# A change to a kernel

A Trainium2 kernel in raw Bass for eight cores. Each change is traced through the code before it is run; then its result is given, and at the end why.

## The inputs

From the reference program:

~~~python
D_MODEL = 1024
BATCH = 8
SEQ = 4096
DEPTH = 1
D_ATTN = D_MODEL // 2
D_LRU = D_MODEL - D_ATTN
DIFF_HEAD_DIM = 64
N_DIFF_HEADS = D_ATTN // (2 * DIFF_HEAD_DIM)
DIFF_V_DIM = 2 * DIFF_HEAD_DIM
Q_BLOCK = 128
NUM_BUCKETS = 32
MAX_DISTANCE = 128
LRU_BLOCKS = 8
LRU_BLOCK_DIM = D_LRU // LRU_BLOCKS
CONV_WIDTH = 4
LRU_C = 8.0
D_FF = int(math.ceil(D_MODEL * 8 / 3 / 256) * 256)
D_IN = 3 * D_ATTN + 2 * D_LRU
NORM_EPS = 1e-6
def setup_inputs(seed: int = 0) -> dict:
    key = jax.random.key(seed)
    ks = jax.random.split(key, 24)
    f32 = jnp.float32
    def nrm(k, shape, scale):
        return jax.random.normal(k, shape, f32) * scale
    def gain(k, shape):
        return 1.0 + 0.05 * jax.random.normal(k, shape, f32)
    u = jax.random.uniform(ks[13], (DEPTH, 2, D_LRU), f32, 0.9, 0.999)
    a0 = u ** (1.0 / LRU_C)
    lru_lambda = jnp.log(a0) - jnp.log1p(-a0)
    return {
        "x": jax.random.normal(ks[0], (BATCH, SEQ, D_MODEL), f32),
        "attn_norm_g": gain(ks[1], (DEPTH, D_MODEL)),
        "w_in": nrm(ks[2], (DEPTH, D_MODEL, D_IN), D_MODEL ** -0.5),
        "lambda_q1": nrm(ks[3], (DEPTH, DIFF_HEAD_DIM), 0.1),
        "lambda_k1": nrm(ks[4], (DEPTH, DIFF_HEAD_DIM), 0.1),
        "lambda_q2": nrm(ks[5], (DEPTH, DIFF_HEAD_DIM), 0.1),
        "lambda_k2": nrm(ks[6], (DEPTH, DIFF_HEAD_DIM), 0.1),
        "subln_g": gain(ks[7], (DEPTH, DIFF_V_DIM)),
        "rel_bias": nrm(ks[8], (NUM_BUCKETS, N_DIFF_HEADS), 0.5),
        "conv_w": nrm(ks[9], (DEPTH, CONV_WIDTH, D_LRU), CONV_WIDTH ** -0.5),
        "conv_b": nrm(ks[10], (DEPTH, D_LRU), 0.01),
        "w_rg": nrm(ks[11], (DEPTH, 2, LRU_BLOCKS, LRU_BLOCK_DIM, LRU_BLOCK_DIM), LRU_BLOCK_DIM ** -0.5),
        "b_rg": nrm(ks[12], (DEPTH, 2, D_LRU), 0.01),
        "w_ig": nrm(ks[14], (DEPTH, 2, LRU_BLOCKS, LRU_BLOCK_DIM, LRU_BLOCK_DIM), LRU_BLOCK_DIM ** -0.5),
        "b_ig": nrm(ks[15], (DEPTH, 2, D_LRU), 0.01),
        "lru_lambda": lru_lambda,
        "w_out": nrm(ks[16], (DEPTH, D_MODEL, D_MODEL), D_MODEL ** -0.5),
        "ffn_norm_g": gain(ks[17], (DEPTH, D_MODEL)),
        "w_gate": nrm(ks[18], (DEPTH, D_MODEL, D_FF), D_MODEL ** -0.5),
        "w_up": nrm(ks[19], (DEPTH, D_MODEL, D_FF), D_MODEL ** -0.5),
        "w_down": nrm(ks[20], (DEPTH, D_FF, D_MODEL), D_FF ** -0.5),
        "final_norm_g": gain(ks[21], (D_MODEL,)),
    }
~~~

## The kernel

This version passes the check below. Parts that the changes do not touch are left out, as marked.

~~~python
import math
import contextlib
import numpy as np
import ml_dtypes
import concourse.bass as bass
import concourse.mybir as mybir
from concourse.bass_utils import run_bass_kernel_spmd
F32 = mybir.dt.float32
BF16 = mybir.dt.bfloat16
ALU = mybir.AluOpType
AF = mybir.ActivationFunctionType
AXX = mybir.AxisListType.X
P = 128
T = 4096
D = 1024
NT = T // P
TB = 512
NB = T // TB
DC = D // P
D_IN = 2560
D_FF = 2816
FC = D_FF // P
NH = 4
EPS = 1e-6
LAMBDA_INIT = 0.8 - 0.6 * math.exp(-0.3 * 0)
GV_LEN = 1280
STRIP_W = 1153
PC_G1, PC_G2, PC_CW, PC_CB, PC_BR, PC_BI, PC_LL, PC_SG = 0, 8, 16, 32, 36, 44, 52, 60
CC_NLAM, CC_SG, CC_CS, CC_CS2 = 0, 1, 2, 10
UNITS = [(h, qb) for qb in range(NB - 1, -1, -1) for h in range(NH)]
NU = len(UNITS)
NSTEP = NU * NT
NPT = 6
# ... lines 34 to 37 left out
def is_near(g):
    u, kt = divmod(g, NT)
    delta = kt * P - UNITS[u][1] * TB
# ... lines 41 to 44 left out
def close_at(u):
    qb = UNITS[u + 1][1]
    return 1 if qb >= 2 else (7 if qb == 0 else 11)
class Chain:
    def __init__(self, sem):
        self.sem = sem
# ... lines 51 to 57 left out
def dram_tensors(k, nc):
    def din(name, shape, dt=F32):
        return nc.dram_tensor(name, list(shape), dt, kind="ExternalInput").ap()
    def scratch(name, shape, dt=BF16):
        return nc.dram_tensor(name, list(shape), dt, kind="Internal").ap()
    k.x_d = din("x", [T, D])
    k.w_in_d = din("w_in", [D, D_IN])
    k.w_out_d = din("w_out", [D, D])
    k.w_gate_d = din("w_gate", [D, D_FF])
    k.w_up_d = din("w_up", [D, D_FF])
    k.w_down_d = din("w_down", [D_FF, D])
    k.prm_d = din("prm", [P, 64])
    k.lamv_d = din("lamv", [P, 256])
    k.gfin_d = din("gfin", [P, D])
    k.wbd_d = din("wbd", [P, 16, P])
    k.relb_d = din("relb", [32, 4])
    k.oh_d = din("oh", [32, GV_LEN])
    k.ident_d = din("ident", [P, P], BF16)
    k.out_d = nc.dram_tensor("out", [T, D], F32, kind="ExternalOutput").ap()
    k.q_s = scratch("q_s", [P, NH, T])
# ... lines 78 to 81 left out
    k.w_out_b = scratch("w_out_b", [D, D])
    k.w_gate_b = scratch("w_gate_b", [D, D_FF])
    k.w_up_b = scratch("w_up_b", [D, D_FF])
    k.w_down_b = scratch("w_down_b", [D_FF, D])
    k.gv_t = nc.dram_tensor("gv_scr", [NH, GV_LEN], F32, kind="Internal")
# ... lines 87 to 92 left out
def pool_consts(k, pool):
# ... lines 94 to 96 left out
    for what in "XVKG":
        c0 = COLS[what]
        pool.dma_start(out=k.w_in[:, :, c0:c0 + 512], in_=k.w_in_v[:, :, c0:c0 + 512]).then_inc(k.d_win[what], 16)
    pool.dma_start(out=k.wbd[:], in_=k.wbd_d).then_inc(k.d_wbd, 16)
    pool.dma_start(out=k.w_in[:, :, 0:512], in_=k.w_in_v[:, :, 0:512]).then_inc(k.d_win["Q"], 16)
    pool.memset(k.Vt[:, :, :, P:P + 1], 1.0)
def load_x(k, sp, t):
    if t >= XT:
        sp.wait_ge(k.s_nb, t - XT + 1)
    sp.dma_start(out=k.xt[t % XT][:], in_=k.x_d[t * P:(t + 1) * P, :]).then_inc(k.d_xt[t % XT], 16)
def sp_consts(k, sp):
    load_x(k, sp, 0)
    sp.dma_start(out=k.prm[:], in_=k.prm_d).then_inc(k.d_prm, 16)
    sp.dma_start(out=k.ident[:], in_=k.ident_d).then_inc(k.d_prm, 16)
    for t in range(1, 4):
        load_x(k, sp, t)
    sp.dma_start(out=k.lamv, in_=k.lamv_d).then_inc(k.d_lam, 16)
# ... lines 114 to 116 left out
    sp.dma_start(out=k.gv_t.ap(), in_=k.gv_sb).then_inc(k.d_gv, 16)
def gv_cols(n):
    return min(512, GV_LEN - n * 512)
def gv_bank(k, n):
    return k.pj[3][0:NH, :] if n == 2 else k.pzt[0:NH, n, :]
# ... lines 122 to 160 left out
XT = 4
RING = 3
GROUPS = [(w, c) for w, cs in (("X", (0, 1)), ("V", (0, 1)), ("X", (2, 3)), ("V", (2, 3)), ("K", (0, 1, 2, 3)),
                               ("G", (0, 1, 2, 3)), ("Q", (0, 1, 2, 3))) for c in cs]
NG = len(GROUPS)
def group(i, what, c):
    return NG * i + GROUPS.index((what, c))
def bank(k, what, c):
    return k.pj[GROUPS.index((what, c)) % 4]
def width(i):
    return TB + 1 if i == NB - 1 else TB
def first(i):
    return 1 if i == 0 else 0
def tokens(i):
    return slice(i * TB - 1 + first(i), i * TB - 1 + width(i))
# ... lines 176 to 181 stand in the diff
            cols = slice(first(i - 1), width(i - 1))
            for c in range(4):
                m = 4 * (i - 1) + c
                sp.wait_ge(k.s_a, 2 * m + 2)
                sp.dma_start(out=k.a_s[:, c, tokens(i - 1)], in_=k.A[:, m % RING, 1, cols]).then_inc(k.d_as[m % RING], 16)
                sp.wait_ge(k.s_u, m + 1)
# ... lines 188 to 193 stand in the diff
                sp.wait_ge(k.s_gk, 4 * i + c + 1)
                sp.dma_start(out=k.g_s[:, c, blk], in_=k.st[c][:]).then_inc(k.d_st[c], 16)
            for c in range(4):
                if i + 2 < NB:
                    load_x(k, sp, 4 * (i + 2) + c)
                sp.wait_ge(k.s_qk, 4 * i + c + 1)
                sp.dma_start(out=k.q_s[:, c, blk], in_=k.st[c][:]).then_inc(k.d_st[c], 16)
def pool_front(k, pool):
    def gated(m, d):
        W = width(m // 4)
        pool.wait_ge(k.s_ri, 4 * m + 2 * d + 2)
        I = k.I[:, m % 4, d, 0:W]
        pool.tensor_tensor(out=I, in0=I, in1=k.XC[:, m % 4, 0:W], op=ALU.mult).then_inc(k.s_ix, 1)
    for m in range(4 * NB):
# ... lines 208 to 211 left out
def pe_front(k, pe):
    def turn(t):
# ... lines 214 to 216 left out
        for j in range(DC):
            m = pe.transpose(out=k.ptr[t % 2][:, j, :], in_=k.nb[t % 2][:, j * P:(j + 1) * P], identity=k.ident[:])
        m.then_inc(k.s_tr, 1)
    def project(i, what, c, j0=0, n=DC):
# ... lines 221 to 225 left out
        for j in range(j0, j0 + n):
            if what == "V":
                m = pe.matmul(k.pj[g % 4][:], lhsT=nT[:, j, c * P:(c + 1) * P], rhs=k.w_in[:, j, COLS["V"]:COLS["V"] + 512],
                              start=(j == 0), stop=(j == DC - 1))
            else:
                m = pe.matmul(k.pj[g % 4][:], lhsT=k.w_in[:, j, c0:c0 + P], rhs=nT[:, j, :], start=(j == 0), stop=(j == DC - 1))
        if j0 + n == DC:
            m.then_inc(k.s_pj, 1)
    def wait_group(i, what, c):
# ... lines 235 to 237 left out
        elif i:
            wait_kept(k, pe, i - 1, *GROUPS[NG + g - 4])
# ... lines 240 to 243 left out
    def gate(i, r):
# ... lines 245 to 248 left out
        if i < NB - 1:
            if q >= 2:
                pe.wait_ge(k.s_ri, q - 1)
            g = pe.matmul(k.pzt[:, q % 2, :], lhsT=w, rhs=k.XCb[:, c, 0:TB], start=True, stop=True)
        else:
            pe.wait_ge(k.s_ri, max(q - 1, 16 * i))
            pe.matmul(k.pzt[:, 2 * (q % 2), :], lhsT=w, rhs=k.XCb[:, c, 0:TB], start=True, stop=True)
            g = pe.matmul(k.pzt[:, 2 * (q % 2) + 1, 0:1], lhsT=w, rhs=k.XCb[:, c, TB:TB + 1], start=True, stop=True)
        g.then_inc(k.s_g, 1)
# ... lines 258 to 260 left out
    for i in range(NB):
# ... lines 262 to 268 left out
        for j in range(16):
# ... lines 270 to 272 left out
            if i + 1 < NB and j in TURN_AFTER:
                turn(4 * (i + 1) + TURN_AFTER.index(j))
def act_front(k, act):
    own = Chain(k.s_st)
    squared = {}
    def square(t):
        act.wait_ge(k.d_xt[t % XT], 16 * (t // XT + 1))
        if t >= 2:
            act.wait_ge(k.s_tr, t - 1 if t < 4 else 4 * (t // 4))
            act.wait_ge(own.sem, squared[t - 2])
        squared[t] = own.link(act.activation(out=k.nb[t % 2][:], in_=k.xt[t % XT][:], func=AF.Square, accum_out=k.stat[:, t:t + 1]))
    def rstd(t, n):
        act.wait_ge(own.sem, own.n)
        own.link(act.activation(out=k.stat[:, NT + t:NT + t + n], in_=k.stat[:, t:t + n], func=AF.Ln, scale=1.0 / D, bias=EPS))
        act.wait_ge(own.sem, own.n)
        act.activation(out=k.stat[:, 2 * NT + t:2 * NT + t + n], in_=k.stat[:, NT + t:NT + t + n], func=AF.Exp,
                       scale=-0.5).then_inc(k.s_rstd, 1)
    def keep_v(i, c):
        act.wait_ge(k.s_pj, group(i, "V", c) + 1)
        act.copy(out=k.Vt[:, 4 * i + c, :, 0:P], in_=bank(k, "V", c)[:].rearrange("p (h d) -> p h d", h=NH)).then_inc(k.s_vk, 1)
    def keep_g(i, c):
        act.wait_ge(k.s_pj, group(i, "G", c) + 1)
        if i:
            act.wait_ge(k.d_st[c], 32 * i)
        act.activation(out=k.st[c][:], in_=bank(k, "G", c)[:], func=AF.Gelu_apprx_tanh).then_inc(k.s_gk, 1)
    def sigmoid(i, r):
        c, d, typ = r // 4, r % 4 // 2, r % 2
        m, q, W = 4 * i + c, 16 * i + r, width(i)
        act.wait_ge(k.s_g, q + 1)
        if typ == 1 and i:
            act.wait_ge(k.s_u, m - 3)
        if i < NB - 1:
# ... lines 305 to 308 left out
        act.activation(out=(k.I if typ else k.R)[:, c, d, 0:W], in_=z, func=AF.Sigmoid,
                       bias=k.prm[:, pc:pc + 1]).then_inc(k.s_ri, 1)
    def decay(m):
        b, c = divmod(m, 4)
        W = width(b)
        act.wait_ge(k.s_ri, 4 * m + 4)
        if m >= RING:
            act.wait_ge(k.s_car, m - RING + 1)
            act.wait_ge(k.d_as[m % RING], 16 * (m // RING))
            act.wait_ge(k.d_us[m % RING], 16 * (m // RING))
            act.wait_ge(k.d_hs[m % RING], 16 * (m // RING))
        for d in range(2):
            cc = CC_CS + 4 * d + c
            act.activation(out=k.A[:, m % RING, d, 0:W], in_=k.R[:, c, d, 0:W], func=AF.Exp,
                           scale=k.cst[:, cc:cc + 1]).then_inc(k.s_a, 1)
        for d in range(2):
            cc = CC_CS2 + 4 * d + c
            act.activation(out=k.U[:, m % RING, d, 0:W], in_=k.R[:, c, d, 0:W], func=AF.Exp,
                           scale=k.cst[:, cc:cc + 1]).then_inc(k.s_sq, 1)
    def root(m):
        U = k.U[:, m % RING, :, 0:width(m // 4)]
        act.wait_ge(k.s_sq, 2 * (m + 1))
        act.activation(out=U, in_=U, func=AF.Ln, scale=-1.0, bias=1.0).then_inc(k.s_ln, 1)
        act.wait_ge(k.s_ln, m + 1)
        act.activation(out=U, in_=U, func=AF.Exp, scale=0.5).then_inc(k.s_le, 1)
    act_loads(k, act)
    for t in range(4):
# ... lines 336 to 342 stand in the diff
            act.wait_ge(k.s_dve0, DVE_CONSTS)
            act.wait_ge(k.d_gv, 16)
        for c in range(4):
            if i:
                decay(m0 + c)
            if i < NB and c:
                keep_v(i, c)
            if i:
                root(m0 + c)
            if c == 0:
                if i + 1 < NB:
                    square(t0)
                if i < NB:
                    keep_v(i, 0)
        if i + 1 < NB:
            for s in range(1, 4):
                square(t0 + s)
            rstd(t0, 4)
        if i < NB:
            for c in range(4):
# ... lines 363 to 368 stand in the diff
        dve.wait_ge(k.s_rstd, t + 1 if t < 4 else 4 + t // 4)
        if t >= 2:
            dve.wait_ge(k.s_tr, t - 1)
        dve.tensor_scalar(out=k.nb[t % 2][:], in0=k.xt[t % XT][:], scalar1=k.stat[:, 2 * NT + t:2 * NT + t + 1], scalar2=None,
                          op0=ALU.mult).then_inc(k.s_nb, 1)
    def keep_turned(t):
        i, s = divmod(t, 4)
        dve.wait_ge(k.s_tr, t + 1)
        if i >= 2 and s == 0:
            dve.wait_ge(k.s_pj, NG * (i - 1))
        dve.tensor_tensor(out=k.nT[i % 2][:, :, s * P:(s + 1) * P], in0=k.ptr[t % 2][:],
                          in1=k.prm[:, PC_G1:PC_G1 + DC].unsqueeze(2).to_broadcast([P, DC, P]), op=ALU.mult).then_inc(k.s_nT, 1)
    def keep_x(i, c):
# ... lines 382 to 386 left out
        dve.wait_ge(k.s_pj, group(i, "X", c) + 1)
        dve.tensor_copy(out=X[:, 3:TB + 3], in_=bank(k, "X", c)[:]).then_inc(k.s_xev, 1)
    def conv(i, c):
# ... lines 390 to 395 left out
        if i:
            dve.wait_ge(k.s_ix, 2 * (m - 3))
# ... lines 398 to 407 left out
    def cast(i, c):
# ... lines 409 to 411 left out
        if i:
            dve.wait_ge(k.s_g, 4 * (m - 3))
        dve.tensor_copy(out=k.XCb[:, c, 0:W], in_=k.XC[:, c, 0:W]).then_inc(k.s_xcb, 1)
    def scan(m):
        b, c = divmod(m, 4)
        W, cols = width(b), slice(first(b), width(b))
        U = k.U[:, m % RING, :, 0:W]
        dve.wait_ge(k.s_le, m + 1)
        dve.wait_ge(k.s_ix, 2 * m + 2)
        dve.tensor_tensor(out=U, in0=U, in1=k.I[:, c, :, 0:W], op=ALU.mult).then_inc(k.s_u, 1)
        dve.wait_ge(k.s_u, m + 1)
        if b:
            dve.wait_ge(k.s_car, m - 3)
        H = k.U[:, m % RING, 0, cols]
        dve.tensor_tensor_scan(out=H, data0=k.A[:, m % RING, 0, cols], data1=H, initial=k.carry[:, c:c + 1] if b else 0.0,
                               op0=ALU.mult, op1=ALU.add).then_inc(k.s_scan, 1)
    def carry(m):
        b, c = divmod(m, 4)
# ... lines 430 to 435 stand in the diff
    def keep_q(i, c):
        dve.wait_ge(k.s_pj, group(i, "Q", c) + 1)
        dve.wait_ge(k.d_st[c], 32 * i + 16)
        dve.tensor_scalar(out=k.st[c][:], in0=bank(k, "Q", c)[:], scalar1=0.125, scalar2=None, op0=ALU.mult).then_inc(k.s_qk, 1)
    dve.wait_ge(k.d_prm, 32)
    for t in range(4):
# ... lines 442 to 446 left out
    for i in range(NB + 1):
        m0 = 4 * (i - 1)
        if i < NB:
            keep_x(i, 0)
            conv(i, 0)
            keep_x(i, 1)
            cast(i, 0)
            conv(i, 1)
# ... lines 455 to 460 stand in the diff
            conv(i, 2)
        if i:
            carry(m0)
        if i < NB:
            keep_k(i, 0)
            cast(i, 2)
# ... lines 467 to 469 left out
        if i < NB:
# ... lines 471 to 473 left out
        if i < NB:
# ... lines 475 to 482 left out
        if i + 1 < NB:
# ... lines 484 to 487 left out
        for c in range(4):
            if i + 1 < NB:
                keep_turned(t0 + c)
            if i < NB:
                keep_q(i, c)
            if i + 1 < NB and c < 2:
                scale(t0 + c + 2)
CASTS = [("out", r) for r in range(DC)] + [("gate", r) for r in range(DC)] + [("up", r) for r in range(DC)] + \
# ... lines 496 to 498 left out
def cast(k, pool, n):
    what, r = CASTS[n]
    src, dst = {"out": (k.w_out_d, k.w_out_b), "gate": (k.w_gate_d, k.w_gate_b), "up": (k.w_up_d, k.w_up_b),
                "down": (k.w_down_d, k.w_down_b)}[what]
    done = k.d_cast_down[r >= F0[1]] if what == "down" else k.d_cast[what]
    pool.dma_start(out=dst[r * P:(r + 1) * P, :], in_=src[r * P:(r + 1) * P, :]).then_inc(done, 16)
# ... lines 505 to 510 left out
for _h in range(2):
    for _f in range(F0[_h], F0[_h] + FH[_h]):
        USES += [("G", _f), ("U", _f)]
    USES += [("D", _h, _n2, _s) for _n2 in range(2) for _s in range(4)]
# ... lines 515 to 529 left out
def close_step(u):
    base = NT * (u + 1)
    if u == NU - 1:
        return base + 3
    return base + (close_at(u) if u < NH else max(close_at(u), 3))
def norm_step(u):
    return close_step(u) + (6 if u < NH else 4)
def turn_step(u):
    return close_step(u) + (10 if u < NH else 6)
def turned_step(u):
    return turn_step(u) + 1
def start_step(i):
    s = turned_step(NH * (i + 1) - 1) + 1
    return s + s % 2
FFN_FROM = start_step(0)
def slot(k, g):
    return k.ps_f if k.in_f[g] else k.ps_s
def block(i):
    return NB - 1 - i
def scan_step(k, u):
    s = NT * u + (24 if UNITS[u][1] < 4 else 12)
    i = u // NH
    return max(s, k.at[use(i - 2, "U", FC - 1)] + 1) if i >= 2 else s
def resume(program, g, due):
    while due is not None and due <= g:
        due = next(program, None)
    return due
# ... lines 557 to 568 stand in the diff
        if u:
            sp.wait_ge(k.s_y, u)
        for dst, src in ((k.A2, k.a_s), (k.U2, k.u_s), (k.H2, k.h_s), (k.G2, k.g_s)):
            sp.dma_start(out=dst[:], in_=src[:, c, blk]).then_inc(k.d_lru, 16)
    def weights():
        for i in range(NB):
            for what in LOADS:
                n = load(i, *what)
                yield k.at[k.last[n - WR]] if n >= WR else (60 + 10 * n if n < 4 else 130)
                if i == 0 and what in (("out", 0, 0), ("gate", 0), ("up", 0)):
                    sp.wait_ge(k.d_cast[what[0]], 16 * DC)
# ... lines 580 to 583 left out
                if what[0] == "out":
                    _, eh, n2 = what
                    src = k.w_out_v[:, 4 * eh:4 * eh + 4, n2 * 512:(n2 + 1) * 512]
                    dst = k.wr[n % WR][:].rearrange("p (e n) -> p e n", e=4)
                elif what[0] == "down":
                    _, h, n2, t = what
                    f0, f1 = F0[h] + 4 * t, min(F0[h] + 4 * t + 4, F0[h] + FH[h])
                    src = k.w_down_v[:, f0:f1, n2 * 512:(n2 + 1) * 512]
                    dst = k.wr[n % WR][:].rearrange("p (e n) -> p e n", e=4)[:, 0:f1 - f0, :]
                else:
                    src = (k.w_gate_v if what[0] == "gate" else k.w_up_v)[:, :, what[1] * 256:(what[1] + 1) * 256]
                    dst = k.wr[n % WR][:].rearrange("p (j n) -> p j n", j=DC)
                sp.dma_start(out=dst, in_=src).then_inc(k.d_w[n % WR], 16)
    def tiles():
        for t in range(4 * NB + HR):
            if t >= HR:
                i, s = divmod(t - HR, 4)
                r0 = block(i) * TB + s * P
                yield k.at[use(i, "D", 1, 1, s)] + 5
                sp.wait_ge(k.s_ot, t - HR + 1)
                sp.dma_start(out=k.out_d[r0:r0 + P, :], in_=k.hblk[t % HR][:]).then_inc(k.d_ot[t % HR], 16)
            if t < 4 * NB:
                i, s = divmod(t, 4)
                r0 = block(i) * TB + s * P
                if t >= HR:
                    yield k.at[use((t - HR) // 4, "D", 1, 1, (t - HR) % 4)] + 6
                    sp.wait_ge(k.d_ot[t % HR], 16 * (t // HR))
# ... lines 611 to 628 stand in the diff
    w_due, x_due = next(w), next(x)
# ... lines 630 to 637 stand in the diff
        x_due = resume(x, g, x_due)
    for t in range(HR):
        sp.wait_ge(k.d_ot[t], 16 * len(range(t, 4 * NB, HR)))
def pool_weave(k, pool):
    def rstd_heads(u):
        pool.wait_ge(k.s_var, u + 1)
# ... lines 644 to 648 left out
    def rstd_tile(c, squares):
# ... lines 650 to 653 left out
        own.link(pool.tensor_scalar(out=k.rsf[:, c:c + 1], in0=k.rsf[:, c:c + 1], scalar1=D * EPS, scalar2=None, op0=ALU.add))
        pool.wait_ge(own.sem, own.n)
        pool.tensor_tensor(out=k.rsf[:, c:c + 1], in0=k.rsf[:, c:c + 1], in1=k.mhalf[:, 0:1], op=ALU.pow).then_inc(k.s_rsf, 1)
    def norms():
        for i in range(NB):
            for s in range(4):
                yield k.at[use(i, "O", s, 1)] + (2 if s == 3 else 3)
                rstd_tile(s, 16 * i + 2 * s + 2)
            for s in range(4):
# ... lines 663 to 668 stand in the diff
    for g in range(k.end):
        if g in CAST_STEPS:
            pool.wait_ge(k.s_pv, g - LAG)
            cast(k, pool, FRONT_CASTS + CAST_STEPS.index(g))
        v = min(g // NT, NU) - 1
        if v >= 0 and g == close_step(v) + 3:
# ... lines 675 to 678 left out
def pe_weave(k, pe):
    def scores(g):
        u, kt = divmod(g, NT)
        h, _ = UNITS[u]
        spare = g < FFN_FROM or k.spare_from <= g < k.spare_to
        k.in_f[g] = spare and g > 0 and not k.in_f[g - 1]
        if k.in_f[g] and newest[0] is not None:
            pe.wait_ge(k.s_free, max(newest[0], newest[1]) + 1)
        before = last_scores[k.in_f[g]]
# ... lines 688 to 698 stand in the diff
        u, kt = divmod(g, NT)
        h, _ = UNITS[u]
        if is_near(g):
            pe.wait_ge(k.s_mul, NEAR_BEFORE[g] + 1)
        else:
            pe.wait_ge(k.s_p, g + 1)
        for r, (w, s) in enumerate(OUT):
            if kt == 0 and r % 3 == 0:
                if u:
                    pe.wait_ge(k.s_oo, 3 * (u - 1) + r // 3 + 1)
            m = pe.matmul(out_region(k, r), lhsT=k.PT[g % NPT][:, w, s * P:(s + 1) * P], rhs=k.Vt[:, kt, h, 0:129],
                          start=(kt == 0 and r % 3 == 0), stop=(kt == NT - 1 and r in (2, 5, 7)))
        m.then_inc(k.s_pv, 1)
    def turn(u):
# ... lines 713 to 718 left out
        for s in range(4):
            t = pe.transpose(out=k.ps_t[:, s, :], in_=k.on[:, s, :], identity=k.ident[:])
# ... lines 721 to 745 left out
    def slot_now(i, *what):
        n = load(i, *what)
        return k.wr[n % WR][:].rearrange("p (j n) -> p j n", j=DC if what[0] in ("gate", "up") else 4)
    def ffn(i):
        mix = k.mix[i % 2]
        def out_projection(s, n2):
            r = use(i, "O", s, n2)
            bank = open_bank(r)
            for e in range(DC):
                w = (slot_of if s == 0 and e % 4 == 0 else slot_now)(i, "out", e // 4, n2)
                m = pe.matmul(bank, lhsT=mix[:, e, s * P:(s + 1) * P], rhs=w[:, e % 4, :], start=(e == 0), stop=(e == DC - 1))
                if e == DC - 1:
                    end_use(r, m)
                yield MM
            for eh in range(2):
                k.last[load(i, "out", eh, n2)] = r
        def turn_norm(s):
            while k.step < k.at[use(i, "O", s, 1)] + (7 if s == 3 else 5):
                yield None
# ... lines 765 to 771 left out
            for j in range(DC):
                m = pe.transpose(out=bank[:, j, :], in_=k.nb2[s % 2][:, j * P:(j + 1) * P], identity=k.ident[:])
                if j == DC - 1:
                    end_use(r, m)
                yield TP
        def gate_up(what, load_what, f):
# ... lines 778 to 780 left out
            for j in range(DC):
                m = pe.matmul(bank, lhsT=w[:, j, f % 2 * P:(f % 2 + 1) * P], rhs=mix[:, j, :], start=(j == 0), stop=(j == DC - 1))
                if j == DC - 1:
                    end_use(r, m)
                yield MM
            k.last[load(i, load_what, f // 2)] = r
        def down(h, n2, s):
            r = use(i, "D", h, n2, s)
            bank = open_bank(r)
            for f in range(FH[h]):
# ... lines 791 to 796 left out
                yield MM
            for t in range(3):
                k.last[load(i, "down", h, n2, t)] = r
        while k.step < start_step(i):
            yield None
        pe.wait_ge(k.s_mixa, NH * (i + 1))
        pe.wait_ge(k.s_y, 4 * (i + 1))
        for s in range(3):
            yield from out_projection(s, 0)
            yield from out_projection(s, 1)
        yield from turn_norm(0)
        yield from out_projection(3, 0)
        yield from out_projection(3, 1)
        k.spare_from, k.spare_to = k.step + 1, NSTEP
        for s in range(1, 4):
            yield from turn_norm(s)
        k.spare_to = k.at[use(i, "T", 3)] + 2
        while k.step < k.spare_to:
            yield None
        pe.wait_ge(k.s_free, use(i, "T", 3) + 1)
        for h in range(2):
            for f in range(F0[h], F0[h] + FH[h]):
                yield from gate_up("G", "gate", f)
                yield from gate_up("U", "up", f)
            for n2 in range(2):
                for s in range(4):
                    yield from down(h, n2, s)
    def ffns():
        for i in range(NB):
            yield from ffn(i)
    def fill(due):
        while due > 0:
            cost = next(filler, 0)
            if cost == 0:
                k.over = True
                return 0
            if cost is None:
# ... lines 834 to 839 stand in the diff
        g = k.step
        if g < NSTEP:
            scores(g)
        v = min(g // NT, NU) - 1
        if v >= 0 and g == turn_step(v):
            turn(v)
        due = fill(due + FILL)
        if LAG <= g < NSTEP + LAG:
# ... lines 848 to 854 stand in the diff
        act.activation(out=k.strip32[:, h, :], in_=k.strip32[:, h, :], func=AF.Exp).then_inc(k.s_strip, 1)
    def exponentials(g):
        u, kt = divmod(g, NT)
        h, qb = UNITS[u]
        act.wait_ge(k.s_s, g + 1)
        if is_near(g):
            n = NEAR_BEFORE[g]
            if n >= 2:
                act.wait_ge(k.s_mul, n - 1)
            act.activation(out=k.P32[n % 2][:], in_=slot(k, g)[:], func=AF.Exp).then_inc(k.s_p, 1)
        else:
            if g >= NPT:
                act.wait_ge(k.s_pv, g - NPT + 1)
            side = 1 if kt * P > qb * TB else 0
            act.activation(out=k.PT[g % NPT][:], in_=slot(k, g)[:], func=AF.Exp,
                           bias=k.farb[:, h, side:side + 1]).then_inc(k.s_p, 1)
    def square(r, t, c):
# ... lines 872 to 875 left out
        own.link(act.activation(out=k.tg[:, n2, :], in_=k.hblk[t % HR][:, n2 * 512:(n2 + 1) * 512], func=AF.Square,
                                accum_out=k.stat2[:, c:c + 1]))
    def tanh(i, f):
# ... lines 879 to 883 left out
        act.activation(out=k.tg[:, f % 2, :], in_=k.bank[r], func=AF.Tanh, scale=0.5).then_inc(k.s_tanh, 1)
    def ffns():
        for i in range(NB):
            for s in range(4):
                for n2 in range(2):
                    r = use(i, "O", s, n2)
                    yield k.at[r] + (1 if s == 3 else 2)
                    square(r, 4 * i + s, 2 * s + n2)
            for h in range(2):
                for f in range(F0[h], F0[h] + FH[h]):
                    yield k.at[use(i, "G", f)]
                    tanh(i, f)
            for n2 in range(2):
                for s in range(4):
# ... lines 898 to 912 stand in the diff
    def add_bias(g):
        u, kt = divmod(g, NT)
        h, qb = UNITS[u]
        J = kt * P - qb * TB + 640
        if u < NH:
            dve.wait_ge(k.s_strip, h + 1)
        dve.wait_ge(k.s_p, g + 1)
        if g >= NPT:
            dve.wait_ge(k.s_pv, g - NPT + 1)
        dve.tensor_tensor(out=k.PT[g % NPT][:], in0=k.P32[NEAR_BEFORE[g] % 2][:],
                          in1=k.strip32[:, h, J:J - TB:-1].unsqueeze(1).to_broadcast([P, 2, TB]),
                          op=ALU.mult).then_inc(k.s_mul, 1)
    def keep_output(u):
        dve.wait_ge(k.s_pv, NT * (u + 1))
# ... lines 927 to 941 left out
    def subtract(u):
        dve.wait_ge(own.sem, own.n)
        own.link(dve.tensor_tensor(out=k.diff[:], in0=k.oo[:, 0:4, 0:P], in1=k.oo[:, 4:8, 0:P], op=ALU.add))
        dve.wait_ge(own.sem, own.n)
        own.link(dve.tensor_tensor(out=k.oo[:, 0:4, 0:P], in0=k.diff[:], in1=k.diff[:], op=ALU.mult))
# ... lines 947 to 949 left out
    def normalize(u):
# ... lines 951 to 953 left out
        dve.tensor_tensor(out=k.on[:], in0=k.diff[:], in1=k.rs[:].unsqueeze(2).to_broadcast([P, 4, P]),
                          op=ALU.mult).then_inc(k.s_on, 1)
    def mix_free(u):
        if u >= 2 * NH:
            dve.wait_ge(k.s_ffn, use(u // NH - 2, "U", FC - 1) + 1)
    def keep_turned(u):
        i, h = divmod(u, NH)
        mix_free(u)
# ... lines 962 to 971 stand in the diff
        dve.wait_ge(k.d_lru, 64 * (u + 1))
        if i:
            dve.wait_ge(k.s_car2, u - 3)
        dve.tensor_tensor_scan(out=k.U2[:, ::-1], data0=k.A2[:, ::-1], data1=k.U2[:, ::-1],
                               initial=k.carry2[:, c:c + 1] if i else 0.0, op0=ALU.mult, op1=ALU.add).then_inc(k.s_scan2, 1)
    def add_forward(u):
        c = u % 4
        dve.wait_ge(k.s_scan2, u + 1)
        dve.tensor_copy(out=k.carry2[:, c:c + 1], in_=k.U2[:, 0:1]).then_inc(k.s_car2, 1)
        dve.tensor_tensor(out=k.H2[:], in0=k.H2[:], in1=k.U2[:], op=ALU.add).then_inc(k.s_h2, 1)
    def gated(u):
# ... lines 983 to 985 left out
        dve.tensor_tensor(out=k.mix[i % 2][:, 4 + c, :], in0=k.H2[:], in1=k.G2[:], op=ALU.mult).then_inc(k.s_y, 1)
# ... lines 987 to 991 left out
    def scale(i, s):
# ... lines 993 to 996 left out
        dve.tensor_scalar(out=k.nb2[s % 2][:], in0=k.hblk[t % HR][:], scalar1=k.rsf[:, s:s + 1], scalar2=math.sqrt(D),
                          op0=ALU.mult, op1=ALU.mult).then_inc(k.s_nb2, 1)
    def keep_norm(i, s):
        r = use(i, "T", s)
        dve.wait_ge(k.s_ffn, r + 1)
        dve.tensor_tensor(out=k.mix[i % 2][:, :, s * P:(s + 1) * P],
                          in0=k.bank[r][:],
                          in1=k.prm[:, PC_G2:PC_G2 + DC].unsqueeze(2).to_broadcast([P, DC, P]), op=ALU.mult).then_inc(k.s_free, 1)
    def finish(i, s):
# ... lines 1006 to 1008 left out
        dve.scalar_tensor_tensor(out=k.hblk[t % HR][:], in0=k.hblk[t % HR][:], scalar=k.rsf[:, 4 + s:5 + s],
                                 in1=k.gfin[:], op0=ALU.mult, op1=ALU.mult).then_inc(k.s_ot, 1)
    def ffns():
# ... lines 1012 to 1017 left out
        yield 100
        dve.wait_ge(k.d_gfin, 16)
        dve.tensor_scalar(out=k.gfin[:], in0=k.gfin[:], scalar1=math.sqrt(D), scalar2=None, op0=ALU.mult).then_inc(k.s_gfin, 1)
        for i in range(NB):
            for s in range(4):
                for n2 in range(2):
                    yield k.at[use(i, "O", s, n2)]
                    out_tile(i, s, n2)
                if i and s == 0:
                    yield k.at[use(i - 1, "D", 1, 1, 3)] + 4
                    finish(i - 1, 3)
                if s:
                    yield k.at[use(i, "O", s - 1, 1)] + 4
                    scale(i, s - 1)
                if s == 2:
                    yield k.at[use(i, "T", 0)]
                    keep_norm(i, 0)
            for s in (1, 2):
                yield k.at[use(i, "T", s)]
                keep_norm(i, s)
            yield k.at[use(i, "O", 3, 1)] + 5
            scale(i, 3)
            yield k.at[use(i, "T", 3)]
            keep_norm(i, 3)
            for h in range(2):
                for f in range(F0[h], F0[h] + FH[h]):
                    r = use(i, "G", f)
                    yield k.at[r]
                    dve.wait_ge(k.s_tanh, FC * i + f + 1)
                    dve.scalar_tensor_tensor(out=k.tg[:, f % 2, :], in0=k.tg[:, f % 2, :], scalar=1.0, in1=k.bank[r],
                                             op0=ALU.add, op1=ALU.mult).then_inc(k.s_free, 1)
                    r = use(i, "U", f)
                    yield k.at[r]
                    dve.wait_ge(k.s_ffn, r + 1)
                    dve.wait_ge(k.s_free, r)
                    dve.scalar_tensor_tensor(out=k.actT[:, f - F0[h], :], in0=k.tg[:, f % 2, :], scalar=0.5, in1=k.bank[r],
                                             op0=ALU.mult, op1=ALU.mult).then_inc(k.s_free, 1)
                for n2 in range(2):
                    for s in range(4):
                        r = use(i, "D", h, n2, s)
                        yield k.at[r]
                        add_residual(r, 4 * i + s, n2)
                        if h == 1 and n2 == 1 and s:
                            yield k.at[use(i, "D", 1, 1, s - 1)] + 4
# ... lines 1062 to 1077 stand in the diff
                add_forward(u)
            elif g == scan_step(k, u) + 2:
                gated(u)
            if 0 <= v < NH and kt == 1:
                keep_output(v)
            if is_near(g):
                add_bias(g)
# ... lines 1085 to 1096 left out
        if v >= NH and g == NT * (v + 1) + 2:
            keep_output(v)
def build_nc():
    nc = bass.Bass("TRN2", target_bir_lowering=False)
    k = Kern()
    dram_tensors(k, nc)
    pe, act, dve, pool, sp = nc.tensor, nc.scalar, nc.vector, nc.gpsimd, nc.sync
    es = contextlib.ExitStack()
    with es:
        def sem(name):
            return es.enter_context(nc.semaphore(name))
        def left(st, name, shape, dt=F32):
            return st.enter_context(nc.sbuf_tensor("sb_" + name, list(shape), dt, side="left"))
        def right(st, name, shape, dt=F32):
            return st.enter_context(nc.sbuf_tensor("sb_" + name, list(shape), dt, side="right"))
        def psum(st, name, shape, dt=F32):
            return st.enter_context(nc.psum_tensor("ps_" + name, list(shape), dt))
        k.d_prm, k.d_lam, k.d_wbd, k.d_rel, k.d_gv = sem("d_prm"), sem("d_lam"), sem("d_wbd"), sem("d_rel"), sem("d_gv")
# ... lines 1115 to 1118 left out
        k.d_xt = [sem("d_xt%d" % i) for i in range(XT)]
        k.s_st, k.s_rstd, k.s_nb, k.s_tr, k.s_nT = sem("act_norm"), sem("rstd"), sem("nb"), sem("transposed"), sem("nT")
        k.s_pj, k.s_xev, k.s_vk, k.s_kk, k.s_gk, k.s_qk = (sem("projected"), sem("x_kept"), sem("v_kept"), sem("k_kept"),
                                                           sem("g_kept"), sem("q_kept"))
        k.s_lru, k.s_xc, k.s_xcb, k.s_g, k.s_ri, k.s_ix = (sem("dve_lru"), sem("xc"), sem("xcb"), sem("gates"), sem("sigmoids"),
                                                           sem("ix"))
        k.s_a, k.s_sq, k.s_ln, k.s_le, k.s_u = sem("decay"), sem("decay_sq"), sem("ln"), sem("root"), sem("u")
        k.s_scan, k.s_car = sem("scan"), sem("carry")
# ... lines 1127 to 1133 stand in the diff
        k.s_oo, k.s_close, k.s_var, k.s_eps = sem("oo"), sem("close"), sem("variance"), sem("var_eps")
        k.s_rstdo, k.s_on, k.s_tro, k.s_mixa = sem("rstd_o"), sem("on"), sem("turned"), sem("mixA")
        k.d_gfin, k.s_gfin = sem("d_gfin"), sem("gfin")
        k.d_h, k.d_ot = [sem("d_h%d" % i) for i in range(HR)], [sem("d_ot%d" % i) for i in range(HR)]
        k.d_w = [sem("d_w%d" % i) for i in range(WR)]
        k.s_ffn, k.s_free, k.s_tanh, k.s_nb2, k.s_ot = sem("ffn"), sem("free"), sem("tanh"), sem("nb2"), sem("ot")
        k.s_sq2, k.s_psum, k.s_rsf = sem("squares"), sem("pool_sum"), sem("rstd_f")
        k.prm = left(es, "prm", [P, 64])
        k.ident = left(es, "ident", [P, P], BF16)
        k.cst = left(es, "cst", [P, 48])
# ... lines 1144 to 1156 stand in the diff
            k.relb = right(st, "relb", [32, 4])
            k.XR = [right(st, "XR%d" % i, [P, TB + 4]) for i in range(2)]
            k.hal = right(st, "hal", [P, 4, 3])
            k.XC = right(st, "XC", [P, 4, TB + 1])
            k.XCb = right(st, "XCb", [P, 4, TB + 1], BF16)
            k.R = right(st, "R", [P, 4, 2, TB + 1], BF16)
            k.I = right(st, "I", [P, 4, 2, TB + 1], BF16)
            k.A = right(st, "A", [P, RING, 2, TB + 1])
            k.U = right(st, "U", [P, RING, 2, TB + 1])
            k.oh = k.XC[0:32].rearrange("p a b -> p (a b)")[:, 0:GV_LEN]
            k.gv_sb = k.A[0:NH].rearrange("p a b c -> p (a b c)")[:, 0:GV_LEN]
            k.lamv = k.U[:, 0, 0, 0:256]
            k.tmpl = k.U[:, 0, 0, 256:320]
            k.pj = [psum(st, "pj%d" % i, [P, TB]) for i in range(4)]
            k.pzt = psum(st, "pzt", [P, 4, TB])
            k.ptr = [k.pzt[:, 2 + i, :].bitcast(BF16).rearrange("p (j q) -> p j q", j=DC) for i in range(2)]
            pool_consts(k, pool)
            sp_consts(k, sp)
            pe_consts(k, pe)
# ... lines 1176 to 1209 stand in the diff
            k.ps_t = psum(st, "t", [P, DC, P], BF16)
# ... lines 1211 to 1217 stand in the diff
    half = 16
    ret = np.where(rel > 0, half, 0)
    n = np.abs(rel)
    max_exact = half // 2
    nf = np.maximum(n, 1).astype(np.float32)
    large = max_exact + (np.log(nf / max_exact) / math.log(128 / max_exact) * (half - max_exact)).astype(np.int32)
    large = np.minimum(large, half - 1)
    return ret + np.where(n < max_exact, n, large)
def host_constants():
    m = np.arange(GV_LEN)
    bucket = t5_bucket_np(m - 640)
    oh = np.zeros((32, GV_LEN), np.float32)
# ... lines 1230 to 1232 left out
def pack_inputs(inp):
    f = np.float32
    prm = np.zeros((P, 64), f)
    prm[:, 0:8] = inp["attn_norm_g"][0].reshape(DC, P).T
    prm[:, 8:16] = inp["ffn_norm_g"][0].reshape(DC, P).T
# ... lines 1238 to 1249 left out
    gfin = np.ascontiguousarray(np.broadcast_to(inp["final_norm_g"][None, :], (P, D))).astype(f)
    wbd = np.zeros((P, 16, P), f)
    for d in range(2):
        for typ, key in enumerate(("w_rg", "w_ig")):
# ... lines 1254 to 1259 left out
    shared = {
        "w_in": np.ascontiguousarray(inp["w_in"][0]), "w_out": np.ascontiguousarray(inp["w_out"][0]),
        "w_gate": np.ascontiguousarray(inp["w_gate"][0]), "w_up": np.ascontiguousarray(inp["w_up"][0]),
        "w_down": np.ascontiguousarray(inp["w_down"][0]),
        "prm": prm, "lamv": lamv, "gfin": gfin, "wbd": wbd,
# ... lines 1265 to 1280 left out
~~~

## The check

Each version is built for the chip and then run in the instruction-level simulator with its race detector on. The run must end, and the outputs must be finite and agree with the reference within bounds. A version can fail by a data race, a semaphore race, a deadlock, NaN or inf, wrong values, a read of memory that it has not written, or a refusal by the build. The simulator fills memory that was never written with NaN and refuses most reads of bytes that still belong to an earlier tile.

## Change 1, to the kernel above

~~~diff
--- before.py
+++ after.py
@@ -176,6 +176,24 @@
 TURN_AFTER = (5, 8, 10, 12)
 def wait_kept(k, pe, i, what, c):
     pe.wait_ge({"X": k.s_xev, "V": k.s_vk, "K": k.s_kk, "G": k.s_gk, "Q": k.s_qk}[what], 4 * i + c + 1)
+def load_strip(k, sp, h):
+    src = bass.AP(tensor=k.gv_t, offset=h * GV_LEN, ap=[[1, P], [1, STRIP_W]])
+    sp.dma_start(out=k.strip32[:, h, :], in_=src).then_inc(k.d_strip[h], 16)
+def front_over(k, engine):
+    engine.wait_ge(k.s_pj, NG * NB)
+    engine.wait_ge(k.s_g, 16 * NB)
+    engine.wait_ge(k.s_ri, 16 * NB)
+    engine.wait_ge(k.s_ix, 8 * NB)
+    engine.wait_ge(k.s_qk, 4 * NB)
+    engine.wait_ge(k.s_scan, 4 * NB)
+    engine.wait_ge(k.s_car, 4 * NB)
+    for c in range(4):
+        engine.wait_ge(k.d_st[c], 32 * NB)
+    for p in range(RING):
+        n = len(range(p, 4 * NB, RING))
+        engine.wait_ge(k.d_as[p], 16 * n)
+        engine.wait_ge(k.d_us[p], 16 * n)
+        engine.wait_ge(k.d_hs[p], 16 * n)
 def sp_front(k, sp):
     for i in range(NB + 1):
         if i:
@@ -188,6 +206,11 @@
                 sp.dma_start(out=k.u_s[:, c, tokens(i - 1)], in_=k.U[:, m % RING, 1, cols]).then_inc(k.d_us[m % RING], 16)
                 sp.wait_ge(k.s_scan, m + 1)
                 sp.dma_start(out=k.h_s[:, c, tokens(i - 1)], in_=k.U[:, m % RING, 0, cols]).then_inc(k.d_hs[m % RING], 16)
+        if i == NB - 1:
+            sp.wait_ge(k.s_tr, NT)
+            sp.wait_ge(k.d_gv, 16)
+            for h in range(NH):
+                load_strip(k, sp, h)
         if i < NB:
             blk = slice(i * TB, (i + 1) * TB)
             for c in range(4):
@@ -336,7 +359,7 @@
         square(t)
         rstd(t, 1)
     act_consts(k, act)
-    for i in range(NB + 1):
+    for i in range(NB):
         m0 = 4 * (i - 1)
         t0 = 4 * (i + 1)
         if i == 1:
@@ -363,6 +386,13 @@
                 keep_g(i, c)
             for r in range(16):
                 sigmoid(i, r)
+    def last_decays():
+        for m in range(4 * (NB - 1), 4 * NB):
+            decay(m)
+            yield m
+            root(m)
+            yield m
+    return last_decays()
 def dve_front(k, dve):
     own = Chain(k.s_lru)
     def scale(t):
@@ -430,6 +460,10 @@
         W = width(b)
         dve.wait_ge(k.s_scan, m + 1)
         dve.tensor_copy(out=k.carry[:, c:c + 1], in_=k.U[:, m % RING, 0, W - 1:W]).then_inc(k.s_car, 1)
+    def far_bias(h):
+        dve.wait_ge(k.d_strip[h], 16)
+        for i, cc in enumerate((0, STRIP_W - 1)):
+            dve.tensor_copy(out=k.farb[:, h, i:i + 1], in_=k.strip32[:, h, cc:cc + 1]).then_inc(k.s_farb, 1)
     def keep_k(i, c):
         dve.wait_ge(k.s_pj, group(i, "K", c) + 1)
         dve.tensor_copy(out=k.kT[:, c, i * TB:(i + 1) * TB], in_=bank(k, "K", c)[:]).then_inc(k.s_kk, 1)
@@ -455,6 +489,9 @@
             keep_x(i, 2)
             keep_x(i, 3)
             cast(i, 1)
+        if i == NB:
+            for h in range(NH):
+                far_bias(h)
         if i:
             scan(m0)
         if i < NB:
@@ -557,12 +594,8 @@
 def sp_weave(k, sp):
     def load_q(u):
         h, qb = UNITS[u]
-        if u >= 2:
-            sp.wait_ge(k.s_s, NT * (u - 1))
-        sp.dma_start(out=k.q2[u % 2][:], in_=k.q_s[:, h, qb * TB:(qb + 1) * TB]).then_inc(k.d_q[u % 2], 16)
-    def load_strip(h):
-        src = bass.AP(tensor=k.gv_t, offset=h * GV_LEN, ap=[[1, P], [1, STRIP_W]])
-        sp.dma_start(out=k.strip32[:, h, :], in_=src).then_inc(k.d_strip[h], 16)
+        sp.wait_ge(k.s_s, NT * (u - 3))
+        sp.dma_start(out=k.st[u % 4][:], in_=k.q_s[:, h, qb * TB:(qb + 1) * TB]).then_inc(k.d_q[u % 4], 16)
     def load_lru(u):
         i, c = divmod(u, 4)
         blk = slice(block(i) * TB, (block(i) + 1) * TB)
@@ -611,18 +644,7 @@
                 else:
                     yield 70 + 10 * t
                 sp.dma_start(out=k.hblk[t % HR][:], in_=k.x_d[r0:r0 + P, :]).then_inc(k.d_h[t % HR], 16)
-    for c in range(4):
-        sp.wait_ge(k.d_st[c], 32 * NB)
-    load_q(0)
-    load_strip(0)
-    load_q(1)
-    for h in range(1, NH):
-        load_strip(h)
-    for p in range(RING):
-        n = len(range(p, 4 * NB, RING))
-        sp.wait_ge(k.d_as[p], 16 * n)
-        sp.wait_ge(k.d_us[p], 16 * n)
-        sp.wait_ge(k.d_hs[p], 16 * n)
+    front_over(k, sp)
     load_lru(0)
     sp.dma_start(out=k.gfin[:], in_=k.gfin_d).then_inc(k.d_gfin, 16)
     w, x = weights(), tiles()
@@ -630,8 +652,8 @@
     for g in range(k.end):
         u, kt = divmod(g, NT)
         if g < NSTEP:
-            if kt == 0 and 2 <= u + 1 < NU:
-                load_q(u + 1)
+            if kt == 0 and 4 <= u + 2 < NU:
+                load_q(u + 2)
             if u + 1 < NU and g == scan_step(k, u) + 3:
                 load_lru(u + 1)
         w_due = resume(w, g, w_due)
@@ -663,6 +685,7 @@
                 yield k.at[use(i, "D", 1, 1, s)] + 3
                 rstd_tile(4 + s, 16 * i + 12 + s + 1)
     own = Chain(k.s_psum)
+    front_over(k, pool)
     pool.memset(k.mhalf[:], -0.5).then_inc(k.s_eps, 1)
     n = norms()
     due = next(n)
@@ -688,11 +711,11 @@
         if before is not None:
             pe.wait_ge(k.s_p, before + 1)
         last_scores[k.in_f[g]] = g
-        if kt == 0:
-            pe.wait_ge(k.d_q[u % 2], 16 * (u // 2 + 1))
+        if kt == 0 and u >= 4:
+            pe.wait_ge(k.d_q[u % 4], 16 * (u // 4))
         for w in range(2):
             rows = slice(w * 64, (w + 1) * 64)
-            m = pe.matmul(slot(k, g)[:, w, :], lhsT=k.kT[rows, h, kt * P:(kt + 1) * P], rhs=k.q2[u % 2][rows, :],
+            m = pe.matmul(slot(k, g)[:, w, :], lhsT=k.kT[rows, h, kt * P:(kt + 1) * P], rhs=k.st[u % 4][rows, :],
                           start=True, stop=True)
         m.then_inc(k.s_s, 1)
     def values(g):
@@ -834,6 +857,9 @@
                 return 0
             due -= cost
         return due
+    pe.wait_ge(k.s_qk, 4 * NB)
+    pe.wait_ge(k.s_gk, 4 * NB)
+    pe.wait_ge(k.s_ri, 16 * NB)
     filler = ffns()
     k.over, k.step, due = False, 0, 0.0
     while not k.over:
@@ -848,7 +874,7 @@
             values(g - LAG)
         k.step += 1
     k.end = k.step + 10
-def act_weave(k, act):
+def act_weave(k, act, last_decays):
     own = Chain(k.s_sq2)
     def strip(h):
         act.wait_ge(k.s_farb, 2 * (h + 1))
@@ -898,15 +924,17 @@
                     r = use(i, "D", 1, n2, s)
                     yield k.at[r] + 2
                     square(r, 4 * i + s, 8 + 2 * s + n2)
-    strip(0)
+    next(last_decays)
+    next(last_decays)
     a = ffns()
     due = next(a)
     for g in range(k.end):
         if g < NSTEP:
             exponentials(g)
+            next(last_decays, None)
             u, kt = divmod(g, NT)
-            if kt == 20 and u + 1 < NH:
-                strip(u + 1)
+            if kt == 10 and u < NH:
+                strip(u)
         due = resume(a, g, due)
 def dve_weave(k, dve):
     own = Chain(k.s_close)
@@ -962,10 +990,6 @@
         dve.wait_ge(k.s_tro, u + 1)
         dve.tensor_scalar(out=k.mix[i % 2][:, h, :], in0=k.ps_t[:, 0:4, :].rearrange("p s q -> p (s q)"),
                           scalar1=k.cst[:, CC_SG:CC_SG + 1], scalar2=None, op0=ALU.mult).then_inc(k.s_mixa, 1)
-    def far_bias(h):
-        dve.wait_ge(k.d_strip[h], 16)
-        for i, cc in enumerate((0, STRIP_W - 1)):
-            dve.tensor_copy(out=k.farb[:, h, i:i + 1], in_=k.strip32[:, h, cc:cc + 1]).then_inc(k.s_farb, 1)
     def backward(u):
         i, c = divmod(u, 4)
         mix_free(u)
@@ -1062,16 +1086,14 @@
                             finish(i, s - 1)
         yield k.at[use(NB - 1, "D", 1, 1, 3)] + 4
         finish(NB - 1, 3)
-    far_bias(0)
     d = ffns()
     due = next(d)
     for g in range(k.end):
         u, kt = divmod(g, NT)
         v = min(u, NU) - 1
         if g < NSTEP:
-            if u == 0 and kt == 20:
-                for h in range(1, NH):
-                    far_bias(h)
+            if g == 10:
+                front_over(k, dve)
             if g == scan_step(k, u):
                 backward(u)
             elif g == scan_step(k, u) + 1:
@@ -1127,7 +1149,7 @@
         k.d_as, k.d_us, k.d_hs = ([sem("d_as%d" % i) for i in range(RING)], [sem("d_us%d" % i) for i in range(RING)],
                                   [sem("d_hs%d" % i) for i in range(RING)])
         k.d_st = [sem("d_st%d" % i) for i in range(4)]
-        k.d_q, k.d_strip = [sem("d_q%d" % i) for i in range(2)], [sem("d_strip%d" % i) for i in range(NH)]
+        k.d_q, k.d_strip = [sem("d_q%d" % i) for i in range(4)], [sem("d_strip%d" % i) for i in range(NH)]
         k.d_lru = sem("d_lru")
         k.s_strip, k.s_scan2, k.s_car2, k.s_h2, k.s_y = sem("strip"), sem("scan2"), sem("carry2"), sem("h2"), sem("y_lru")
         k.s_farb, k.s_s, k.s_p, k.s_pv, k.s_mul = sem("far_bias"), sem("scores"), sem("exponentials"), sem("values"), sem("biased")
@@ -1144,13 +1166,16 @@
         st_kv = contextlib.ExitStack()
         k.kT = left(st_kv, "kT", [P, NH, T], BF16)
         k.Vt = left(st_kv, "Vt", [P, NT, NH, VW], BF16)
+        k.w_in = right(es, "w_in", [P, DC, D_IN], BF16)
+        k.xn = right(es, "xn", [P, 5 * D])
+        k.st = [right(es, "st%d" % i, [P, TB], BF16) for i in range(4)]
+        k.xt = [k.xn[:, i * D:(i + 1) * D] for i in range(XT)]
+        k.nb = [k.xn[:, 4 * D + i * 512:4 * D + (i + 1) * 512].bitcast(BF16) for i in range(2)]
+        k.strip32 = k.xn[:, 0:NH * STRIP_W].rearrange("p (h w) -> p h w", h=NH)
+        k.farb = k.xn[:, NH * STRIP_W:NH * STRIP_W + 2 * NH].rearrange("p (h w) -> p h w", h=NH)
         with contextlib.ExitStack() as st:
             k.wbd = right(st, "wbd", [P, 16, P], BF16)
-            k.w_in = right(st, "w_in", [P, DC, D_IN], BF16)
-            k.xt = [right(st, "xt%d" % i, [P, D]) for i in range(XT)]
-            k.nb = [right(st, "nb%d" % i, [P, D], BF16) for i in range(2)]
             k.nT = [right(st, "nT%d" % i, [P, DC, TB], BF16) for i in range(2)]
-            k.st = [right(st, "st%d" % i, [P, TB], BF16) for i in range(4)]
             k.stat = right(st, "stat", [P, 3 * NT])
             k.carry = right(st, "carry", [P, 4])
             k.tmpc = right(st, "tmpc", [P, 16])
@@ -1176,34 +1201,36 @@
             sp_front(k, sp)
             pool_front(k, pool)
             pe_front(k, pe)
-            act_front(k, act)
+            last_decays = act_front(k, act)
             dve_front(k, dve)
-            nc.all_engine_barrier()
         with st_kv, contextlib.ExitStack() as st:
-            k.strip32 = left(st, "strip32", [P, NH, STRIP_W])
-            k.farb = left(st, "farb", [P, NH, 2])
-            k.q2 = [right(st, "q2_%d" % i, [P, TB], BF16) for i in range(2)]
+            place = k.w_in[:].rearrange("p j n -> p (j n)")
+            used = 0
+            def over(n):
+                nonlocal used
+                used += n
+                return place[:, used - n:used]
+            k.PT = [over(1024).rearrange("p (w q) -> p w q", w=2) for i in range(NPT)]
+            k.P32 = [over(2048).bitcast(F32).rearrange("p (w q) -> p w q", w=2) for i in range(2)]
+            k.gfin = over(2048).bitcast(F32)
+            k.diff = over(1024).bitcast(F32).rearrange("p (s q) -> p s q", s=4)
+            k.on = over(512).rearrange("p (s q) -> p s q", s=4)
+            k.A2, k.U2, k.H2 = (over(1024).bitcast(F32) for i in range(3))
+            k.G2 = over(512)
+            k.tg = over(2048).bitcast(F32).rearrange("p (a q) -> p a q", a=2)
+            k.nb2 = [over(1024), right(st, "nb2", [P, D], BF16)]
             k.mix = [right(st, "mix%d" % i, [P, DC, TB], BF16) for i in range(2)]
-            k.PT = [right(st, "PT%d" % i, [P, 2, TB], BF16) for i in range(NPT)]
-            k.P32 = [right(st, "P32_%d" % i, [P, 2, TB]) for i in range(2)]
             k.oo = right(st, "oo", [P, 8, 129])
             k.rz = right(st, "rz", [P, 8, 1])
-            k.diff = right(st, "diff", [P, 4, P])
-            k.on = right(st, "on", [P, 4, P], BF16)
             k.var = right(st, "var", [P, 4])
             k.rs = right(st, "rs", [P, 4])
             k.mhalf = right(st, "mhalf", [P, 4])
-            k.A2, k.U2, k.H2 = (right(st, n, [P, TB]) for n in ("A2", "U2", "H2"))
-            k.G2 = right(st, "G2", [P, TB], BF16)
             k.carry2 = right(st, "carry2", [P, 4])
             k.hblk = [right(st, "hblk%d" % i, [P, D]) for i in range(HR)]
-            k.nb2 = [right(st, "nb2_%d" % i, [P, D], BF16) for i in range(2)]
             k.actT = right(st, "actT", [P, FH[0], TB], BF16)
             k.wr = [right(st, "wr%d" % i, [P, 2048], BF16) for i in range(WR)]
-            k.tg = right(st, "tg", [P, 2, TB])
             k.stat2 = right(st, "stat2", [P, 16])
             k.rsf = right(st, "rsf", [P, 8])
-            k.gfin = right(st, "gfin", [P, D])
             k.ps_s = psum(st, "s", [P, 2, TB])
             k.ps_f = psum(st, "f", [P, 2, TB])
             k.ps_o = psum(st, "o", [P, 3, TB])
@@ -1211,7 +1238,7 @@
             pe_weave(k, pe)
             sp_weave(k, sp)
             pool_weave(k, pool)
-            act_weave(k, act)
+            act_weave(k, act, last_decays)
             dve_weave(k, dve)
     return nc
 def t5_bucket_np(rel):
~~~

### Trace

1. The diff, hunk by hunk.
   - `load_strip` is hoisted to module level. `front_over` is new and waits on `s_pj, s_g, s_ri, s_ix, s_qk, s_scan, s_car, d_st, d_as, d_us, d_hs`.
   - `sp_front` loads four strips at `i == NB - 1`, after `s_tr >= NT` and `d_gv`.
   - `act_front` runs NB trips. The last block's `decay`/`root` become the generator `last_decays`.
   - `far_bias` moves to `dve_front`, at `i == NB` before `scan(m0)`.
   - `load_q` targets `st[u % 4]`, two units ahead. The start-up loads go, and SP, Pool and (at g=10) DVE run `front_over`.
   - PE reads `st`, and before its weave waits on `s_qk`, `s_gk` and `s_ri`.
   - `act_weave` drops `strip(0)` at the start. `strip(u)` now runs at kt=10.
   - `d_q` has four semaphores. `w_in`, `xn` and `st` outlive the front. `strip32` and `farb` lie over `xn`, and PT, P32 and others over `w_in`. The all-engine barrier goes.

2. Space inside `w_in`, which has 8*2560 = 20480 bf16 elements. PT takes 6144, P32 reaches 10240, gfin 12288, diff 13312, on 13824, A2/U2/H2 16896, G2 17408, tg 19456, nb2[0] 20480. The fit is exact. Inside `xn`, of 5120 floats, strips take 4612 and farb columns 4612 to 4619, inside `nb[1]` (4608 to 5119). The total cannot be formed, since HR, WR and VW are left out.

3. Can the strip DMA overwrite `xt` or `nb` while still in use? It waits `s_tr >= 32`, so all 32 tiles are transposed. Each transpose follows `s_nb` of `scale(t)`, which reads `xt` after `s_rstd`, which follows the squares. The last loads, 28 to 31, are issued at SP trip i=5, and the last turns occur in PE trip i=6, so the wait can be met. `gv_t` is covered by `d_gv`. Closed by `sp.wait_ge(k.s_tr, NT)`.

4. PSUM across the removed barrier: the weave needs 2+2+3+1 = 8 banks, as did the four `pj` and the four of `pzt`. The last readers are `keep_q` (DVE, `s_qk` = 32), G groups (ACT, `s_gk` = 32) and sigmoids (`s_ri` = 128). Earlier groups fall before those on the same engines. `pe.wait_ge(k.s_ri, 16 * NB)` and its two neighbours precede `scores(0)`, so no PE write meets an old reader. `kT` and `Vt` data come from DVE and ACT before those counts. The Vt ones come from Pool before its `s_ix` work, which DVE waits on in `conv` before `s_qk`.

5. Query tiles: for u=0..3 UNITS give qb=7 and h=u, and `keep_q(7, c)` leaves exactly that in `st[c]`. PE waits `s_qk` = 32. For u'=4, loaded at g=64, SP waits `s_s >= 32`, the end of unit 0. PE waits `d_q[0] >= 16`. For u'=31, SP waits 32*28, the end of unit 27, and PE waits `d_q[3] >= 16*7`, the seventh load of that slot (u=7,11,...,31). Consistent. The stores from `st` finish under `front_over`'s `d_st` >= 256 before any reload.

6. PT over `w_in`: ACT writes PT[0] after `s_s >= 1`, set by a PE matmul behind all projections. MATMULs complete in program order, as the Trainium skill's TensorE page states, so the old reads are over. P32 first appears at a near step, around kt 27. Its order rests on the same `s_s`.

7. Does the late `last_decays` deadlock? ACT does `decay(28)` (`s_car >= 26`) and `root(28)`, then exponentials(0), `decay(29)`, exponentials(1), `root(29)`, exponentials(2), `decay(30)`, exponentials(3), `root(30)`, exponentials(4), `decay(31)`. `decay(31)` wants `s_car >= 29` and stores of m=28. DVE's `scan(28)` needs only `s_le >= 29`, given by `root(28)`, and SP's front then stores m=28. PE needs nothing from DVE past `s_qk` in these steps. Pool, SP and DVE reach `front_over` without holding ACT or PE back. No cycle appears.

8. New buffers over the front's old ones: hblk and wr by SP, mhalf by Pool, both after `front_over`. DVE writes `oo` at g=33 and carry2 at 13, both after its `front_over` at g=10. R is last read by decay, which precedes root, `s_le` and the scan. These are ordered.

9. The moved `farb`: who orders its write before its first read? The writer is DVE in trip i=8: `dve.wait_ge(k.d_strip[h], 16)`, then `dve.tensor_copy(out=k.farb...).then_inc(k.s_farb, 1)`. The reader is ACT, `bias=k.farb[:, h, side:side + 1]`. At g=0, u=0, kt=0, qb=7: delta is -3584, far from the diagonal, so the else branch runs with h=0, side=0.

10. Which waits has ACT passed by then? In `exponentials(0)` the only wait is `s_s >= 1`, since `g >= NPT` fails. The one `s_farb` wait is in `strip(h)`: formerly `strip(0)` stood before the loop, and now it is issued after exponentials(10). So g=0 has no direct wait on `s_farb`.

11. Is there an indirect order? PE's `s_s` follows `s_qk >= 32`, incremented by `keep_q(7, 3)` at the end of DVE trip i=7, ahead of `far_bias(0)` in the DVE program. That orders only what precedes it. `s_gk` and `s_ri` come from ACT itself. `decay(28)` waits `s_car >= 26`, i.e. `carry(25)` in trip 7, and stores of m=25, issued by SP before the strips. `root(28)` waits on ACT's own counters. None lies behind the copy.

12. When does the first such order appear? `decay(31)` waits `s_car >= 29`, and `carry(28)` follows `far_bias` on DVE. It is issued after exponentials(4). So exponentials 0 to 4 read `farb[:, 0, 0]` with nothing ordering them after the copy. The copy may be early in practice, as DVE reaches it just after `keep_q(7, 3)`, but `d_strip` can hold DVE there with nothing holding ACT. Those bytes would then be old `nb[1]` data. This is a missing edge, and no semaphore supplies it.

13. The strip exponentials: `strip(u)` at kt=10 waits `s_farb >= 2*(u+1)`, so the in-place Exp follows both copies of that head. `add_bias` waits `s_strip`, and its first near step comes after kt=10 for qb=7. Heads 1 to 3 read farb from g=32 on, after `decay(31)`'s wait. Only unit 0's opening steps are exposed.

14. Weighing. The overlays, bank handover, query slots and interleaving are covered. The unclosed place is DVE's write of `farb` against ACT's read at g=0 to 4, because the removed early `strip(0)` and the barrier were the ordering edges. A detector that follows semaphore order should report this as a data race in SBUF whatever the actual timing. Wrong values would need the copy to be late, and come second. Expected: failure by a data race on `farb`. The residual chance of a pass is that the detector judges by observed timing.

Verdict before the run: it fails with a data race (chance of passing: 13 in 100).

### Result

The version failed with a data race.

~~~text
RaceCondition: Single-core race (core 0)
READ(sb_xn) without proper synchronization with prior op WRITE(sb_xn) which is DVE instruction #480, but this READ is only synchronized with DVE instructions through #479.
Prior Instruction I-4917 : DVE TensorCopy out=[dt.float32@sb_xn_set+4612:[[5120, 128], [1, 1]]] in=[dt.float32@sb_xn_set:[[5120, 128], [1, 1]]]  update:S[far_bias]++1
Current Instruction I-25907 : ACT Activation out=[dt.bfloat16@sb_w_in_set:[[20480, 128], [1, 1024]]] in=[dt.float32@ps_s_set:[[1024, 128], [1, 1024]], dt.float32@sb_xn_set+4612:[[5120, 128], [1, 1]], 1, 0] func=ActivationFunctionType.Exp  update:S[exponentials]++1
~~~

## Trying a fix

Step 12 found this fault. DVE #480, the write at `sb_xn_set+4612`, is `far_bias(0)`'s copy into `farb[:, 0, 0]`; the ACT Exp into `sb_w_in_set` is an opening far step reading it as bias, ordered only through #479. ACT needs an `s_farb` wait before its loop.

~~~diff
--- before.py
+++ after.py
@@ -927,4 +927,5 @@
     next(last_decays)
     next(last_decays)
+    act.wait_ge(k.s_farb, 2 * NH)
     a = ffns()
     due = next(a)
~~~

Eight increments cover both `farb` columns of all four heads, so every bias read follows its copy. DVE reaches the copies before `scan(28)`, and they need only the strip loads, which SP issues after `s_tr` and `d_gv`; none needs ACT beyond block 7's front, so no cycle forms. `root(28)` is already issued. The remaining risk is another race hidden behind this one, in the overlays or in left-out lines. Chance of passing: 82 in 100.

The patched version passed the check.

The pass confirms that the race is gone and that the added wait causes no deadlock in the simulator; the patched version was not run on a chip. The patch cures the fault with more order than needed: `exponentials(0)` now also waits for the strips of heads 1 to 3, giving up its possible overlap with their loads and copies. Those heads were already covered by `decay(31)`. A wait for one count of `s_farb` there would order the exposed reads.

## Why change 1 failed

The deciding rule, from the message and the Trainium skill's page on the architecture, is that engines are ordered only through semaphores; a copy that usually comes early is not thereby ordered. In the passing kernel the `s_farb` wait of the early `strip(0)` protected the bias reads. A chip is exposed too: if the strip DMA is late, ACT reads old `nb[1]` bytes as bias (not run).

The trace in hindsight. The trace's verdict was right. Steps 9 to 12 decided it, and exponentials 0 to 4 recount as exposed.

Step 14 is false in "the removed early `strip(0)` and the barrier were the ordering edges". In the passing kernel `far_bias(0)` stood in `dve_weave`, after `nc.all_engine_barrier()`, so the barrier could not order it; the wait in `strip(0)` did.

Step 7's "needs only `s_le >= 29`" is false: DVE first waits for the four `d_strip` in `far_bias`, and `scan(28)` also waits for `s_ix >= 58` and `s_car >= 25`. Its finding of no cycle stands, since none of these counts waits on ACT past `root(28)`.

Step 3's transpose order and step 6's "around kt 27" rest on left-out lines. The failing run fits step 14's reading that the checker follows semaphore order. The patched version's pass settles, for the simulator, the overlays, the bank handover and the deadlock question.

To carry over. When a change moves a setup step later in an engine's program, list the waits it carried and check that each later instruction of that engine which relied on them, such as a first read of a per-partition bias, still has an order behind the producer.
